# A change to a kernel

A Trainium2 kernel in raw Bass. Each change is traced through the code before it is run; then its result is given, and at the end why.

## The inputs

From the reference program:

~~~python
D_MODEL = 1024
BATCH = 1
SEQ = 256
DEPTH = 2
MEM_LEN = 256
HEAD_DIM = 64
MIX_WIDTH = 3 * D_MODEL // 4
MEM_WIDTH = D_MODEL - MIX_WIDTH
N_SB_HEADS = MIX_WIDTH // HEAD_DIM
DIFF_V_DIM = 2 * HEAD_DIM
N_DIFF_HEADS = MIX_WIDTH // DIFF_V_DIM
N_MEM_HEADS = 4
MEM_HEAD_DIM = MEM_WIDTH // N_MEM_HEADS
IN_WIDTH = 3 * MIX_WIDTH + MEM_WIDTH
ROPE_DIM = HEAD_DIM // 4
ROPE_THETA = 500000.0
BLOCK_Q = 128
D_FF_DENSE = ((8 * D_MODEL // 3 + 255) // 256) * 256
N_EXPERTS = 8
TOP_K = 2
D_FF_EXPERT = 7 * D_MODEL // 2
N_EVEN = (DEPTH + 1) // 2
N_ODD = DEPTH // 2
EPS = 1e-6
NEG_BIG = -1e30
POS_OFFSET_MAX = 4096
kernel_name = "hybrid_sb_diff_mem_moe_trunk"
_drawn_inputs = setup_inputs
def setup_inputs(seed: int = 0) -> dict:
    key = jax.random.key(seed)
    ks = jax.random.split(key, 24)
    f32 = jnp.float32
    nrm = lambda k, shape, scale: jax.random.normal(k, shape, f32) * scale
    gain = lambda k, shape: 1.0 + 0.02 * jax.random.normal(k, shape, f32)
    x = jax.random.normal(ks[0], (BATCH, SEQ, D_MODEL), f32)
    mem = jax.random.normal(ks[1], (BATCH, MEM_LEN, D_MODEL), f32)
    offset = jax.random.randint(ks[2], (BATCH, 1), 0, POS_OFFSET_MAX, dtype=jnp.int32)
    positions = (offset + jnp.arange(SEQ, dtype=jnp.int32)[None, :]).astype(jnp.int32)
    return {
        "x": x,
        "mem": mem,
        "positions": positions,
        "attn_norm": gain(ks[3], (DEPTH, D_MODEL)),
        "w_in": nrm(ks[4], (DEPTH, D_MODEL, IN_WIDTH), D_MODEL ** -0.5),
        "w_out": nrm(ks[5], (DEPTH, D_MODEL, D_MODEL), D_MODEL ** -0.5),
        "mem_norm": gain(ks[6], (D_MODEL,)),
        "w_mem_kv": nrm(ks[7], (DEPTH, D_MODEL, 2 * MEM_WIDTH), D_MODEL ** -0.5),
        "mem_q_norm": gain(ks[8], (DEPTH, MEM_HEAD_DIM)),
        "mem_k_norm": gain(ks[9], (DEPTH, MEM_HEAD_DIM)),
        "diff_q_norm": gain(ks[10], (N_ODD, HEAD_DIM)),
        "diff_k_norm": gain(ks[11], (N_ODD, HEAD_DIM)),
        "diff_lambda": nrm(ks[12], (N_ODD, 4, HEAD_DIM), 0.1),
        "diff_subln": gain(ks[13], (N_ODD, DIFF_V_DIM)),
        "ffn_norm": gain(ks[14], (DEPTH, D_MODEL)),
        "dense_w_gate_up": nrm(ks[15], (N_EVEN, D_MODEL, 2 * D_FF_DENSE), D_MODEL ** -0.5),
        "dense_w_down": nrm(ks[16], (N_EVEN, D_FF_DENSE, D_MODEL), D_FF_DENSE ** -0.5),
        "w_router": nrm(ks[17], (N_ODD, D_MODEL, N_EXPERTS), D_MODEL ** -0.5),
        "moe_w_gate_up": nrm(ks[18], (N_ODD, N_EXPERTS, D_MODEL, 2 * D_FF_EXPERT), D_MODEL ** -0.5),
        "moe_w_down": nrm(ks[19], (N_ODD, N_EXPERTS, D_FF_EXPERT, D_MODEL), D_FF_EXPERT ** -0.5),
    }
def setup_inputs(seed=0):
    import zlib
    import numpy as np
    out = dict(_drawn_inputs(seed))
    spreads = {}
    factors = {'mem_norm': 8.0,
     'mem_q_norm': 8.0,
     'mem_k_norm': 8.0,
     'diff_q_norm': 4.519,
     'diff_k_norm': 4.628,
     'diff_subln': 4.027}
    for name, (base, spread) in spreads.items():
        noise = np.random.default_rng([zlib.crc32(name.encode()), seed]).standard_normal(out[name].shape)
        drawn = base * np.exp(spread * noise) if base else spread * noise
        out[name] = __import__('jax').numpy.asarray(drawn.astype(out[name].dtype))
    for name, factor in factors.items():
        out[name] = (out[name] * factor).astype(out[name].dtype)
    return out
~~~

## The kernel

This version passes the check below. Parts that the changes do not touch are left out, as marked.

~~~python
import math
from contextlib import ExitStack
import numpy as np
import concourse.bass as bass
from concourse import mybir
ALU = mybir.AluOpType
ACT = mybir.ActivationFunctionType
AX = mybir.AxisListType
F32 = mybir.dt.float32
F32R = mybir.dt.float32r
BF16 = mybir.dt.bfloat16
I32 = mybir.dt.int32
P = 128
BANK = 512
RAW_SLOTS = 6
SPLIT_SLOTS = 3
AHEAD = 2
HEAD = 64
ROPE = HEAD // 4
ROPE_THETA = 500000.0
EPS = 1e-6
NEG_BIG = -2.0 ** 100
def build(nc, x_in, mem, positions, attn_norm, w_in, w_out, mem_norm, w_mem_kv, mem_q_norm, mem_k_norm,
          diff_q_norm, diff_k_norm, diff_lambda, diff_subln, ffn_norm, dense_w_gate_up, dense_w_down,
          w_router, moe_w_gate_up, moe_w_down, out):
    _, S, D = x_in.shape
    TILES = S // P
    KD = D // P
    MIX = 3 * D // 4
    WIN = w_in.shape[2]
    FF = dense_w_down.shape[1]
    E = w_router.shape[2]
    FE = moe_w_down.shape[2]
    HALF = BANK // 2
    SCALE = float(HEAD) ** -0.5
    LAM_INIT = 0.8 - 0.6 * math.exp(-0.3 * 1)
    BLOCK = 4 * BANK
    QKW = 2 * MIX
    NSB = MIX // HEAD
    NDIFF = MIX // (2 * HEAD)
    NMEM = (D - MIX) // HEAD
    IN_GROUPS = WIN // BANK
    FF_GROUPS = FF // HALF
    FE_GROUPS = FE // BANK
    assert TILES == 2 and MIX == 768 and WIN == 5 * BANK and FF % HALF == 0 and FE % BANK == 0 and D == 2 * BANK
    BLK_IN, BLK_OUT = [0, 0], [0, 0]
# ... lines 47 to 53 left out
    BLK_MOE = n
    GU_BLOCKS = 4 * FE_GROUPS
    DOWN_BLOCKS = FE // P // 2
    TURN_BLOCKS = GU_BLOCKS + DOWN_BLOCKS
    assert TURN_BLOCKS % RAW_SLOTS == 0 and TURN_BLOCKS % SPLIT_SLOTS == 0
    UNITS = [NSB + NMEM, NDIFF + NMEM]
    LOGIT, REST, FIRST, SECOND, MASK, PLACE1, TMP = range(7)
    MIXED = [BLK_MEM, BLK_OUT[1]]
    PIECES = 4 * (BLK_OUT[0] - BLK_MEM)
    PIECE_AT = {2: [0, 1], 3: [2, 3], **{i: [i] for i in range(4, PIECES)}}
    SPLIT_AT = [3, 7, 11, 15]
    LAG = 2
    STEP_FILLS = [{0: [("qk0", 1), ("memT", 0), ("memT", 1)], 1: [("memT", 2), ("memT", 3)], 2: [("qk0", 2)], 4: [("qk0", 3)],
# ... lines 67 to 77 left out
    FILL = {name: i for i, name in enumerate(fills)}
    FILL_MOE = len(fills)
    TURN_FILLS = 1 + FE_GROUPS + 4 + 4
    assert TURN_FILLS % 2 == 0
    GATHER_AT = [GU_BLOCKS + 3 + 2 * f for f in range(4)]
    MAX_EXTRA = TILES * S // (P + 1)
    ctx = ExitStack()
    with ctx:
        def sb(name, shape, dt=F32, to=None):
            return (to or ctx).enter_context(nc.sbuf_tensor(name, shape, dt))
        def sem(name):
            return ctx.enter_context(nc.semaphore(name))
# ... lines 90 to 104 left out
        before = sb("before", [P, P], BF16)
# ... lines 106 to 109 left out
        ident_b = sb("ident_b", [P, P], BF16)
        head_gain = sb("head_gain", [P, 2, HEAD])
        memq_gain = sb("memq_gain", [P, 2, HEAD])
        diff_gain = sb("diff_gain", [P, 2, HEAD])
        sub_gain = sb("sub_gain", [P, 2 * HEAD])
        lam4 = sb("lam4", [P, 4, HEAD])
        pos_i = sb("pos_i", [P, TILES], I32)
        norm_r = sb("norm_r", [P, 5, 3, TILES])
        stat = sb("stat", [P, 4, 3, 4])
# ... lines 119 to 125 left out
        head_r = sb("head_r", [P, 7, 2, 24])
        wr = sb("wr", [P, KD, E])
        wr_split = sb("wr_split", [P, KD, 2 * E], F32R)
        logit_t = sb("logit_t", [2 * E, S])
# ... lines 130 to 138 left out
        slot_w = sb("slot_w", [P, 1])
        with ExitStack() as here:
            proj = sb("proj", [P, TILES, WIN], to=here)
            qk_t = sb("qk_t", [P, 7, 2 * S], to=here)
            att = sb("att", [P, 2, 2 * BANK], to=here)
            keep = sb("keep", [P, 2, BANK], to=here)
            att_t = sb("att_t", [P, 2, BANK], to=here)
        with ExitStack() as here:
            h_hi = sb("h_hi", [P, FF // P, S], F32R, to=here)
            h_lo = sb("h_lo", [P, FF // P, S], F32R, to=here)
        with ExitStack() as here:
            e_hi = sb("e_hi", [P, FE // P, P], F32R, to=here)
            e_lo = sb("e_lo", [P, FE // P, P], F32R, to=here)
# ... lines 152 to 155 left out
        ps = ctx.enter_context(nc.psum_tensor("ps", [P, 8, BANK], F32))
        SPARE = 4
        OUT = 6
# ... lines 159 to 165 left out
        head_ready, head_taken = sem("head_ready"), sem("head_taken")
        small_landed, mem_landed = sem("small_landed"), sem("mem_landed")
        x_landed = [sem(f"x_landed{t}") for t in range(TILES)]
        gain_landed, consts_ready = sem("gain_landed"), sem("consts_ready")
        squares_ready, rstd_ready, nat_ready = sem("squares_ready"), sem("rstd_ready"), sem("nat_ready")
        km_copied, sums_ready, head_rstd_ready, heads_normed = (
# ... lines 172 to 186 left out
        def chain(eng, own):
            done = [0]
            def link(ins):
                done[0] += 1
                ins.then_inc(own, 1)
                eng.wait_ge(own, done[0])
            return link
        def taken(eng, f):
            eng.wait_ge(spare_taken[f % 2], f // 2 + 1)
# ... lines 196 to 202 left out
        ACC = {name: (p, sum(q == p for _, q in groups[:i])) for i, (name, p) in enumerate(groups)}
        def group_taken(eng, name):
            p, uses = ACC[name]
            eng.wait_ge(acc_taken[p], uses + 1)
        ACC_MOE = [sum(q == p for _, q in groups) for p in range(2)]
        ACC_TURN = [(FE_GROUPS + 1) // 2, FE_GROUPS // 2]
        NORMS = {"qm0": 0, "km0": 1, "km1": 2, "q": 3, "k": 4, "qm1": 5, "sub": 6}
        NORM_N = [2 * NMEM] * 3 + [2 * 2 * NDIFF] * 2 + [2 * NMEM, 2 * NDIFF]
        NORM_W = [HEAD] * 6 + [2 * HEAD]
        def score_banks(l, u, half):
            z = ps[:, u % 2 if l == 0 else 2 * (u % 2) + half, :]
            return z[:, 0:P], z[:, P:3 * P]
        def memory_scores(l, u):
            return ps[:, u % 2 * (l + 1), :]
        block = ctx.enter_context(nc.Block())
        def rows(w, k0, kn, c0, cn):
            return w[k0 * P:(k0 + kn) * P, c0:c0 + cn].rearrange("(k p) n -> p k n", p=P)
        def halves(slot):
            v = slot.rearrange("p (k h n) -> p k h n", k=4, h=2)
            return v[:, :, 0, :], v[:, :, 1, :]
# ... lines 223 to 233 left out
        def raw_count(n):
            return 16 * sum(len(dense[m]) for m in range(n % RAW_SLOTS, n + 1, RAW_SLOTS))
        RAW_MOE = [16 * (1 + sum(len(dense[m]) for m in range(s, BLK_MOE, RAW_SLOTS))) for s in range(RAW_SLOTS)]
        def wait_raw(eng, n, turn=None):
            s = n % RAW_SLOTS
            if turn is None and n < BLK_MOE:
                eng.wait_ge(raw_landed[s], raw_count(n))
            else:
                at = RAW_MOE[s] + 16 * ((n - BLK_MOE) // RAW_SLOTS)
                eng.wait_ge(raw_landed[s], at if turn is None else turn * (16 * TURN_BLOCKS // RAW_SLOTS) + at)
        @block.sync
        def _(sp):
# ... lines 246 to 248 left out
            for b, parts in enumerate(dense):
                slot = raw[:, b % RAW_SLOTS, :]
                if b >= RAW_SLOTS:
                    sp.wait_ge(lo_ready, b - RAW_SLOTS + 1)
                for h, src in parts:
                    dst = slot.rearrange("p (k n) -> p k n", n=src.shape[2]) if h is None else halves(slot)[h]
                    sp.dma_start(dst, src).then_inc(raw_landed[b % RAW_SLOTS], 16)
                if b == SPLIT_SLOTS - 1:
                    sp.dma_start(proj[:, :, 0:D], mem.rearrange("b (t p) d -> p (b t) d", p=P)).then_inc(mem_landed, 16)
            def turn_loads(i, expert):
                gate_up = moe_w_gate_up[0, bass.ds(expert, 1)].rearrange("e (k p) n -> p (e k) n", p=P)
                down = moe_w_down[0, bass.ds(expert, 1)].rearrange("e (k p) n -> p (e k) n", p=P)
                for b in range(TURN_BLOCKS):
# ... lines 262 to 264 left out
                    if b < GU_BLOCKS:
                        j, half, k = b // 4, b // 2 % 2, b % 2 * 4
                        src = gate_up[:, k:k + 4, half * FE + j * BANK:half * FE + (j + 1) * BANK]
                    else:
                        k = (b - GU_BLOCKS) * 2
                        src = down[:, k:k + 2, :]
                    sp.dma_start(slot.rearrange("p (k n) -> p k n", n=src.shape[2]), src)\
                      .then_inc(raw_landed[n % RAW_SLOTS], 16)
            with sp.Fori(0, E) as i:
                turn_loads(i, i)
            sp.wait_ge(table_ready, 1)
            turns = sp.value_load(table_i[0:1, 0:1], min_val=E, max_val=E + MAX_EXTRA)
            with sp.If(turns > E):
                with sp.Fori(E, turns) as i:
                    expert = sp.value_load(table_i[0:1, bass.ds(i - (E - 1), 1)], min_val=0, max_val=E - 1)
                    turn_loads(i, expert)
# ... lines 281 to 288 left out
        def _(pe):
            def spare(f):
                if f >= 2:
                    taken(pe, f - 2)
                return ps[:, SPARE + f % 2, :]
            def product(dst, hi, lo, slot, c0, cn, first, last):
                pe.matmul(dst, hi, w_hi[:, slot, c0:c0 + cn], start=first, stop=False)
                pe.matmul(dst, lo, w_hi[:, slot, c0:c0 + cn], start=False, stop=False)
                return pe.matmul(dst, hi, w_lo[:, slot, c0:c0 + cn], start=False, stop=last)
            def acc_free(name):
                p, uses = ACC[name]
                if uses:
                    pe.wait_ge(acc_taken[p], uses)
                return p
            def group_tile(b, b0, name, t):
                g, half = divmod(b - b0, 2)
                p = ACC[f"{name}{g}"][0]
                for kk in range(4):
                    k = 4 * half + kk
                    mm = product(ps[:, 2 * p + t, :], t_hi[:, k, t * P:(t + 1) * P], t_lo[:, k, t * P:(t + 1) * P],
                                 b % SPLIT_SLOTS, kk * BANK, BANK, k == 0, k == KD - 1)
                return mm
            def group_block(b, b0, name):
                g, half = divmod(b - b0, 2)
                if half == 0:
                    acc_free(f"{name}{g}")
                pe.wait_ge(lo_ready, b + 1)
                for t in range(TILES):
                    mm = group_tile(b, b0, name, t)
                mm.then_inc(w_used, 1)
            def wide_tile(b, b0, chunks, hi, lo, t):
                for kk in range(2):
                    k = 2 * (b - b0) + kk
                    for h in range(2):
                        mm = product(ps[:, 2 * t + h, :], hi[:, k, t * P:(t + 1) * P], lo[:, k, t * P:(t + 1) * P],
                                     b % SPLIT_SLOTS, kk * D + h * BANK, BANK, k == 0, k == chunks - 1)
                return mm
            def wide_block(b, b0, name, chunks, hi, lo):
                if b == b0:
                    for p in range(2):
                        acc_free(f"{name}{p}")
                pe.wait_ge(lo_ready, b + 1)
                for t in range(TILES):
                    mm = wide_tile(b, b0, chunks, hi, lo, t)
                    if t == 0 and 2 * (b - b0) + 2 == chunks:
                        mm.then_inc(tile0_summed, 1)
                mm.then_inc(w_used, 1)
            def fill_nat(name, f):
                bank = spare(FILL[(name, f)])
                t, c0 = f // 2, 4 * (f % 2)
                for j in range(4):
                    mm = pe.transpose(bank[:, j * P:(j + 1) * P], nat[:, t, (c0 + j) * P:(c0 + j + 1) * P], ident[:])
                mm.then_inc(fill_ready, 1)
            def first_block(name, tile_ready, b, tile_block):
                for t in range(TILES):
                    tile_ready(t)
                    fill_nat(name, 2 * t)
                    fill_nat(name, 2 * t + 1)
                    if t == 0:
                        pe.wait_ge(lo_ready, b + 1)
                    taken(pe, FILL[(name, 2 * t)])
                    mm = tile_block(t)
                mm.then_inc(w_used, 1)
            def all_taken(name):
                for f in (2, 3):
                    taken(pe, FILL[(name, f)])
# ... lines 355 to 369 left out
            def step_fill(l, name, c):
# ... lines 371 to 379 left out
                for j in range(4):
                    a, t = divmod(j, 2)
                    if name == "km":
                        src = km[:, c, t, a * P:(a + 1) * P]
                    else:
                        col = MIX * a + c * P if c < 6 else 3 * MIX + a * P
                        src = proj[:, t, col:col + P]
                    mm = pe.transpose(bank[:, j * P:(j + 1) * P], src, ident[:])
                mm.then_inc(fill_ready, 1)
            def attention(l):
# ... lines 390 to 406 left out
                        taken(pe, FILL[(f"qk{l}", 6)])
                        if u == n_mix:
                            taken(pe, FILL[("km", l)])
                        for t in range(TILES):
                            mm = pe.matmul(memory_scores(l, u)[:, t * S:(t + 1) * S],
                                           qk_t[64 * s:64 * s + 64, 6, c * S + t * P:c * S + (t + 1) * P],
                                           km_t[64 * s:64 * s + 64, l, c, :], start=True, stop=True)
                    mm.then_inc(z_ready, 1)
                def turn(u):
                    bank = spare(FILL[(f"w{l}", u)])
                    if u < n_mix:
                        pe.wait_ge(att_ready, l * NSB + u + 1)
                    else:
                        pe.wait_ge(z_taken[u % 2], (base + u) // 2 + 1)
                    for j in range(3 if u < n_mix else 4):
                        mm = pe.transpose(bank[:, j * P:(j + 1) * P], att[:, u % 2, j * P:(j + 1) * P], ident[:])
                    mm.then_inc(fill_ready, 1)
                def values(u):
                    taken(pe, FILL[(f"w{l}", u)])
                    if base + u >= 2:
                        pe.wait_ge(head_taken, base + u - 1)
                    n = HEAD * (l + 1) if u < n_mix else HEAD
                    for t in range(TILES):
                        if u < n_mix:
                            parts = [[(0, 0)], [(1, 0), (2, 1)]][t]
                            v = proj[:, :, QKW + n * u:QKW + n * (u + 1)]
                        else:
                            parts = [(2 * t, 0), (2 * t + 1, 1)]
                            v = vm[:, l, :, n * (u - n_mix):n * (u - n_mix + 1)]
                        for j, s in parts:
                            mm = pe.matmul(ps[:, OUT + u % 2, t * n:(t + 1) * n], att_t[:, u % 2, j * P:(j + 1) * P],
                                           v[:, s, :], start=(j == parts[0][0]), stop=(j == parts[-1][0]))
                    mm.then_inc(head_ready, 1)
                step_fill(l, f"qk{l}", 0)
                for s in range(U + LAG + 1):
                    for name, c in STEP_FILLS[l].get(s, []):
                        step_fill(l, name, c)
                    if l == 0 and 0 <= s - LAG < U:
                        turn(s - LAG)
                    if s < U:
                        scores(s)
                    for i in PIECE_AT.get(s, []) if l == 0 else []:
                        piece(i)
                    if l == 1 and 0 <= s - LAG < U:
                        turn(s - LAG)
                    if s > LAG:
                        values(s - LAG - 1)
            pe.wait_ge(consts_ready, 1)
            for l in range(2):
                acc_free(f"in{l}.0")
                first_block(f"xT{l}", lambda t: pe.wait_ge(nat_ready, [0, 3][l] * TILES + t + 1), BLK_IN[l],
                            lambda t: group_tile(BLK_IN[l], BLK_IN[l], f"in{l}.", t))
                for f in (1, 3):
                    taken(pe, FILL[(f"xT{l}", f)])
                for b in range(BLK_IN[l] + 1, MIXED[l]):
                    group_block(b, BLK_IN[l], f"in{l}.")
                for g in (3, 4):
                    group_taken(pe, f"in{l}.{g}")
                if l == 1:
                    pe.wait_ge(heads_normed, 6)
                attention(l)
                pe.wait_ge(head_taken, sum(UNITS[:l + 1]))
                if l == 1:
                    pe.wait_ge(heads_normed, 8)
                for p in range(2):
                    acc_free(f"out{l}.{p}")
                first_block(f"oT{l}", lambda t: None, BLK_OUT[l],
                            lambda t: wide_tile(BLK_OUT[l], BLK_OUT[l], KD, t_hi, t_lo, t))
                for b in range(BLK_OUT[l] + 1, BLK_OUT[l] + KD // 2):
                    if b == BLK_OUT[l] + 2:
                        for f in (1, 3):
                            taken(pe, FILL[(f"oT{l}", f)])
                    wide_block(b, BLK_OUT[l], f"out{l}.", KD, t_hi, t_lo)
                if l == 1:
                    pe.wait_ge(wr_ready, 1)
                    for t in range(TILES):
                        pe.wait_ge(nat_ready, 4 * TILES + t + 1)
                        fill_nat("fT1", 2 * t)
                        fill_nat("fT1", 2 * t + 1)
                        logits = ps[:, OUT, t * P:(t + 1) * P]
                        for k in range(KD):
                            if k % 4 == 0:
                                taken(pe, FILL[("fT1", 2 * t + k // 4)])
                            tokens = slice(t * P, (t + 1) * P)
                            pe.matmul(logits[0:2 * E], wr_split[:, k, :], t_hi[:, k, tokens], start=(k == 0), stop=False)
                            mm = pe.matmul(logits[0:E], wr_split[:, k, 0:E], t_lo[:, k, tokens], start=False, stop=(k == KD - 1))
                    mm.then_inc(logits_ready, 1)
                if l == 1:
                    break
                acc_free("ff0")
                first_block("fT0", lambda t: pe.wait_ge(nat_ready, 2 * TILES + t + 1), BLK_FF,
                            lambda t: group_tile(BLK_FF, BLK_FF, "ff", t))
                for f in (1, 3):
                    taken(pe, FILL[("fT0", f)])
                for b in range(BLK_FF + 1, BLK_IN[1]):
                    if b < BLK_FD:
                        group_block(b, BLK_FF, "ff")
                    else:
                        taken(pe, FILL[("hT", b - BLK_FD)])
                        wide_block(b, BLK_FD, "fd", FF // P, h_hi, h_lo)
                    j, odd = divmod(b - BLK_FF - 3, 2)
                    if odd == 0 and 0 <= j < FF_GROUPS:
                        bank = spare(FILL[("hT", j)])
                        p, uses = ACC[f"ff{j}"]
                        pe.wait_ge(acc_taken[p], uses + 1)
                        for i in range(4):
                            c, t = divmod(i, 2)
                            mm = pe.transpose(bank[:, i * P:(i + 1) * P],
# ... lines 515 to 527 left out
            def gather(f, bank):
                part = (n_hi, n_lo)[f % 2]
                for j in range(4):
                    k = f // 2 * 4 + j
                    for t in range(TILES):
                        mm = pe.matmul(bank[:, j * P:(j + 1) * P], part[:, t, k * P:(k + 1) * P], pick[:, t, :],
                                       start=(t == 0), stop=(t == TILES - 1))
                mm.then_inc(fill_ready, 1)
# ... lines 536 to 542 left out
            turns = pe.value_load(table_i[0:1, 0:1], min_val=E, max_val=E + MAX_EXTRA)
            with pe.Fori(0, turns) as i:
                def turn_taken(f):
                    n = FILL_MOE + f
                    pe.wait_ge(spare_taken[n % 2], i * (TURN_FILLS // 2) + (n // 2 + 1))
                def turn_spare(f):
                    turn_taken(f - 2)
                    return ps[:, SPARE + (FILL_MOE + f) % 2, :]
# ... lines 551 to 599 left out
                    pe.wait_ge(y_lo_ready, i * 2 + (h + 1))
                    pe.matmul(bank, pick_t[:, t, :], y_hi[:, h * BANK:(h + 1) * BANK], start=True, stop=False)
                    pe.matmul(bank, pick_t[:, t, :], y_lo[:, h * BANK:(h + 1) * BANK], start=False, stop=True)\
                      .then_inc(fill_ready, 1)
        @block.scalar
        def _(act):
            link = chain(act, act_step)
            split_at = [0]
            def split(n, turn=None):
                wait_raw(act, n, turn)
                if turn is None:
                    if n >= SPLIT_SLOTS:
                        act.wait_ge(w_used, n - SPLIT_SLOTS + 1)
                else:
                    act.wait_ge(w_used, turn * TURN_BLOCKS + (n - SPLIT_SLOTS + 1))
                act.copy(w_hi[:, n % SPLIT_SLOTS, :], raw[:, n % RAW_SLOTS, :]).then_inc(hi_ready, 1)
            def split_to(n):
                while split_at[0] < n:
                    split(split_at[0])
                    split_at[0] += 1
            def squares(s, src, t):
                if s + t:
                    act.wait_ge(squares_ready, TILES * s + t)
                act.activation(sil[:].rearrange("p a n -> p (a n)"), src[:, t, :], ACT.Square,
                               accum_out=norm_r[:, s, 0, t:t + 1]).then_inc(squares_ready, 1)
            def take_hi(f, dst, want_used=None):
                act.wait_ge(fill_ready, f + 1)
                act.copy(dst, ps[:, SPARE + f % 2, 0:BANK].rearrange("p (a n) -> p a n", a=dst.shape[1])).then_inc(fill_hi, 1)
            def take_nat(name, f):
                t, c0 = f // 2, 4 * (f % 2)
                take_hi(FILL[(name, f)], t_hi[:, c0:c0 + 4, t * P:(t + 1) * P])
            def split_nat(name):
                for f in range(4):
                    take_nat(name, f)
            def norm_and_split(s, added, name, b):
                for t in range(TILES):
                    group_taken(act, f"{added}{t}")
                    squares(s, x, t)
                    if t == 1:
                        split_to(b + SPLIT_SLOTS)
                    for f in (2 * t, 2 * t + 1):
                        take_nat(name, f)
            act.wait_ge(pool_step, 1)
            act.activation(stat[:, 0, 0, :], minus_half[:, 0:4], ACT.Square)
            for t in range(TILES):
                act.wait_ge(x_landed[t], 16)
                squares(0, x, t)
            def bcast(dst, src):
                act.dma_start(dst, src).then_inc(small_landed, 16)
            for l in range(2):
                bcast(head_gain[:, l, :], mem_k_norm[l].partition_broadcast(P))
                bcast(memq_gain[:, l, :], mem_q_norm[l].partition_broadcast(P))
            bcast(diff_gain[:, 0, :], diff_q_norm[0].partition_broadcast(P))
            bcast(diff_gain[:, 1, :], diff_k_norm[0].partition_broadcast(P))
            bcast(sub_gain[:], diff_subln[0].partition_broadcast(P))
            bcast(lam4[:], diff_lambda[0].partition_broadcast(P))
            with nc.allow_non_contiguous_dma(reason="one position a partition"):
                bcast(pos_i[:], positions.rearrange("b (t p) -> p (b t)", p=P))
            bcast(wr[:], w_router[0].rearrange("(k p) e -> p k e", p=P))
            def unit(l, u):
                n_mix, base, p = UNITS[l] - NMEM, l * UNITS[0], u % 2
                a = att[:, p, :]
                if u >= 2:
                    act.wait_ge(fill_ready, FILL[(f"w{l}", u - 2)] + 1)
                if u < n_mix and l == 0:
                    act.wait_ge(z_ready, base + u + 1)
                    act.activation(a[:, 0:3 * P], ps[:, p, 0:3 * P], ACT.Sigmoid, scale=SCALE)
                    act.activation(a[:, 3 * P:6 * P], ps[:, p, 0:3 * P], ACT.Sigmoid, scale=-SCALE)\
                       .then_inc(z_taken[p], 1)
                elif u < n_mix:
                    act.wait_ge(max_ready, NMEM * l + u + 1)
                    for half in range(2):
                        for t, (c0, c1) in enumerate([(0, P), (P, 3 * P)]):
                            v = a[:, half * 3 * P + c0:half * 3 * P + c1]
                            ins = act.activation(v, score_banks(1, u, half)[t], ACT.Exp, scale=SCALE, bias=stat[:, u % 4, 0, 2 * half + t:2 * half + t + 1],
                                                 accum_out=stat[:, u % 4, 1, 2 * half + t:2 * half + t + 1])
                    ins.then_inc(z_taken[p], 1)
                else:
                    act.wait_ge(max_ready, [u - n_mix, NMEM + u][l] + 1)
                    for t in range(TILES):
                        ins = act.activation(a[:, t * S:(t + 1) * S], memory_scores(l, u)[:, t * S:(t + 1) * S], ACT.Exp,
                                             scale=SCALE, bias=stat[:, u % 4, 0, t:t + 1], accum_out=stat[:, u % 4, 1, t:t + 1])
                    ins.then_inc(z_taken[p], 1)
            def take_weights(l, u):
                f = FILL[(f"w{l}", u)]
                act.wait_ge(fill_ready, f + 1)
                if l * UNITS[0] + u >= 2:
                    act.wait_ge(head_ready, l * UNITS[0] + u - 1)
                n = 3 * P if u < UNITS[l] - NMEM else 4 * P
                act.copy(att_t[:, u % 2, 0:n], ps[:, SPARE + f % 2, 0:n]).then_inc(spare_taken[f % 2], 1)
            def take_step_fills(l, s):
                for name, c in STEP_FILLS[l].get(s, []):
                    f = FILL[(name, c)]
                    if name == "memT":
                        take_nat(name, c)
                    elif name != "km" and c % 2 == 0:
                        act.wait_ge(fill_ready, f + 1)
                        act.copy(qk_t[:, c, :], ps[:, SPARE + f % 2, :]).then_inc(spare_taken[f % 2], 1)
            def take_memory(m):
                act.wait_ge(w_used, BLK_MEM + 2 * m + 2)
                kv = ps[:, 2:4, :]
                act.copy(km[:, m, :, :], kv[:, :, 0:4 * HEAD]).then_inc(km_copied, 1)
                act.copy(vm[:, m, :, :], kv[:, :, 4 * HEAD:8 * HEAD]).then_inc(acc_taken[1], 1)
            for l in range(2):
                if l == 0:
                    split_to(1)
                    for f in range(4):
                        take_nat("xT0", f)
                        if f % 2:
                            split_to(1 + (f + 1) // 2)
                for b in range(BLK_IN[l], MIXED[l]):
                    split_to(b + 1 + AHEAD)
                    g, half = divmod(b - BLK_IN[l], 2)
                    if l == 0 and b == 0:
                        act.wait_ge(mem_landed, 16)
                        for t in range(TILES):
                            squares(1, proj[:, :, 0:D], t)
                        act.wait_ge(nat_ready, 2 * TILES)
                    if l == 0 and b == 4:
                        act.wait_ge(small_landed, 16 * 10)
                        act.copy(wr_split[:, :, 0:E], wr[:]).then_inc(wr_hi_ready, 1)
                        act.wait_ge(lam_sums, 1)
                        act.activation(lam[:, 2:4], lam[:, 0:2], ACT.Exp).then_inc(lam_exp, 1)
                    if l == 0 and b == 6:
                        act.wait_ge(ang_ready, 1)
                        act.activation(ang[:, 4, :, :], ang[:, 2, :, :], ACT.Sin)
                        act.activation(ang[:, 5, :, :], ang[:, 3, :, :], ACT.Sin).then_inc(rope_ready, 1)
                    if half and (l == 1 or g % 2 == 0):
                        p, _ = ACC[f"in{l}.{g}"]
                        act.wait_ge(w_used, b + 1)
                        act.copy(proj[:, :, g * BANK:(g + 1) * BANK], ps[:, 2 * p:2 * p + 2, :]).then_inc(acc_taken[p], 1)
                split_to(MIXED[l] + SPLIT_SLOTS)
                f = FILL[(f"qk{l}", 0)]
                act.wait_ge(fill_ready, f + 1)
                act.copy(qk_t[:, 0, :], ps[:, SPARE + f % 2, :]).then_inc(spare_taken[f % 2], 1)
                for s in range(UNITS[l] + LAG):
                    take_step_fills(l, s)
                    if s >= LAG:
                        take_weights(l, s - LAG)
                    if s < UNITS[l]:
                        unit(l, s)
                    if l == 0 and PIECE_AT.get(s, [0])[-1] % 8 == 7:
                        take_memory(PIECE_AT[s][-1] // 8)
                    if l == 0 and s in SPLIT_AT:
                        split_to(split_at[0] + 1)
                split_nat(f"oT{l}")
                for b in range(BLK_OUT[l], BLK_OUT[l] + KD // 2):
                    split_to(b + 1 + AHEAD)
                norm_and_split([2, 4][l], f"out{l}.", f"fT{l}", BLK_OUT[l] + KD // 2)
                if l == 1:
                    break
                for b in range(BLK_FF, BLK_IN[1]):
                    split_to(b + 1 + AHEAD)
                    bb = b - BLK_FF
# ... lines 754 to 769 left out
            def take_gather(f, k):
                act.copy(g_hi[:, k:k + 4, :], ps[:, SPARE + f % 2, :].rearrange("p (a n) -> p a n", a=4))\
                   .then_inc(spare_taken[f % 2], 1)
            for f in (0, 2):
                F = FILL[("gather", f)]
# ... lines 775 to 777 left out
            turns = act.value_load(table_i[0:1, 0:1], min_val=E, max_val=E + MAX_EXTRA)
            with act.Fori(0, turns) as i:
                def filled(f):
                    act.wait_ge(fill_ready, i * TURN_FILLS + (FILL_MOE + f + 1))
# ... lines 782 to 807 left out
        def _(dve):
            link = chain(dve, dve_step)
            split_at = [0]
            def split(n, turn=None):
                if turn is None:
                    dve.wait_ge(hi_ready, n + 1)
                else:
                    dve.wait_ge(hi_ready, turn * TURN_BLOCKS + (n + 1))
                dve.tensor_tensor(w_lo[:, n % SPLIT_SLOTS, :], raw[:, n % RAW_SLOTS, :],
                                  w_hi[:, n % SPLIT_SLOTS, :].bitcast(F32), ALU.subtract).then_inc(lo_ready, 1)
            def split_to(n):
                while split_at[0] < n:
                    split(split_at[0])
                    split_at[0] += 1
            def norm(s, src, t):
                if t == 0:
                    dve.wait_ge(gain_landed, 16 * (s + 1))
                dve.wait_ge(rstd_ready, TILES * s + t + 1)
                dve.scalar_tensor_tensor(out=nat[:, t, :], in0=src[:, t, :], scalar=norm_r[:, s, 2, t:t + 1],
                                         in1=gain[:], op0=ALU.mult, op1=ALU.mult).then_inc(nat_ready, 1)
            his = [0]
            def take_lo(f, dst, hi):
                his[0] += 1
                dve.wait_ge(fill_hi, his[0])
                dve.tensor_tensor(dst, ps[:, SPARE + f % 2, 0:BANK].rearrange("p (a n) -> p a n", a=dst.shape[1]),
                                  hi.bitcast(F32), ALU.subtract).then_inc(spare_taken[f % 2], 1)
            def take_nat(name, f):
                t, c0 = f // 2, 4 * (f % 2)
                take_lo(FILL[(name, f)], t_lo[:, c0:c0 + 4, t * P:(t + 1) * P], t_hi[:, c0:c0 + 4, t * P:(t + 1) * P])
            def split_nat(name):
                for f in range(4):
                    take_nat(name, f)
            def norm_parts(name):
                heads = lambda v, w=HEAD: v.rearrange("p t (h w) -> p t h w", w=w)
                l = int(name[2]) if name[1:2] == "m" else 1
                src, g = {"km": (heads(km[:, l]), head_gain[:, l, :]),
                          "qm": (heads(proj[:, :, 3 * MIX:WIN]), memq_gain[:, l, :]),
                          "q": (heads(proj[:, :, 0:MIX]), diff_gain[:, 0, :]),
                          "k": (heads(proj[:, :, MIX:QKW]), diff_gain[:, 1, :]),
                          "su": (heads(nat[:, :, 0:MIX], 2 * HEAD), sub_gain[:])}[name[:2]]
                return NORMS[name], src, g
            def head_sums(name):
                m, src, _ = norm_parts(name)
                if m:
                    dve.wait_ge(sums_ready, m)
                _, A, N, W = src.shape
                sums = head_r[:, m, 0, 0:A * N].rearrange("p (a n) -> p a n", a=A)
                for a in range(A):
                    sq = hid[:].rearrange("p a n -> p (a n)")[:, 0:N * W].rearrange("p (n w) -> p n w", w=W)
                    link(dve.tensor_tensor(sq, src[:, a], src[:, a], ALU.mult))
                    ins = dve.tensor_reduce(sums[:, a, :], sq, AX.X, ALU.add)
                    if a < A - 1:
                        link(ins)
                ins.then_inc(sums_ready, 1)
            def head_apply(name):
                m, src, g = norm_parts(name)
                _, A, N, W = src.shape
                rstd = head_r[:, m, 1, 0:A * N].rearrange("p (a n) -> p a n", a=A)
                dve.wait_ge(head_rstd_ready, m + 1)
                for a in range(A):
                    ins = dve.tensor_tensor(src[:, a], src[:, a], rstd[:, a].unsqueeze(2).to_broadcast([P, N, W]), ALU.mult)
                    if a == A - 1:
                        link(ins)
                for a in range(A):
                    ins = dve.tensor_tensor(src[:, a], src[:, a], g.unsqueeze(1).to_broadcast([P, N, W]), ALU.mult)
                ins.then_inc(heads_normed, 1)
            def norm_and_split(s, added, order, name, b):
# ... lines 875 to 897 left out
            def lambda_sums():
                dve.wait_ge(small_landed, 16 * 10)
                link(dve.tensor_tensor(hid[:, 0, 0:HEAD], lam4[:, 0, :], lam4[:, 1, :], ALU.mult))
                link(dve.tensor_tensor(hid[:, 0, HEAD:2 * HEAD], lam4[:, 2, :], lam4[:, 3, :], ALU.mult))
                dve.tensor_reduce(lam[:, 0:2], hid[:, 0, 0:2 * HEAD].rearrange("p (a n) -> p a n", a=2), AX.X, ALU.add)\
                   .then_inc(lam_sums, 1)
                dve.wait_ge(lam_sums, 1)
            def lambda_end():
                dve.wait_ge(wr_hi_ready, 1)
                dve.tensor_tensor(wr_split[:, :, E:2 * E], wr[:], wr_split[:, :, 0:E].bitcast(F32), ALU.subtract).then_inc(wr_ready, 1)
                dve.wait_ge(lam_exp, 1)
                link(dve.tensor_tensor(lam[:, 4:5], lam[:, 3:4], lam[:, 2:3], ALU.subtract))
                link(dve.tensor_scalar(lam[:, 4:5], lam[:, 4:5], -LAM_INIT, None, ALU.add))
                link(dve.tensor_scalar(sub_gain[:], sub_gain[:], 1.0 - LAM_INIT, None, ALU.mult))
            def turn_by_position():
                dve.wait_ge(heads_normed, 5)
# ... lines 914 to 931 left out
            def unit(l, u):
                n_mix, base, p = UNITS[l] - NMEM, l * UNITS[0], u % 2
                a = att[:, p, :]
                tiles = [(0, P), (P, 3 * P)]
                if u < n_mix and l == 0:
                    dve.wait_ge(z_taken[p], u // 2 + 1)
                    for t, (c0, c1) in enumerate(tiles):
                        kp = a[:, 3 * P + c0:3 * P + c1][:, ::-1]
                        ins = dve.tensor_tensor_scan(keep[:, p, c0 + 2 * t:c1 + 2 * t][:, ::-1], kp, kp, 1.0, ALU.mult, ALU.bypass)
                    link(ins)
                    for t, (c0, c1) in enumerate(tiles):
                        ins = dve.tensor_tensor(a[:, c0:c1], a[:, c0:c1], keep[:, p, c0 + 2 * t + 1:c1 + 2 * t + 1], ALU.mult)
                    ins.then_inc(att_ready, 1)
                elif u < n_mix:
                    dve.wait_ge(z_ready, base + u + 1)
                    mx = stat[:, u % 4, 0, :]
                    z = ps[:, 2 * p:2 * p + 2, :]
                    for t, (c0, c1) in enumerate(tiles):
                        ins = dve.tensor_reduce(mx[:, t:3 + t:2], z[:, :, c0:c1], AX.X, ALU.max)
                    link(ins)
                    ins = dve.tensor_scalar(mx, mx, -SCALE, None, ALU.mult)
                    ins.then_inc(max_ready, 1)
                else:
                    dve.wait_ge(z_ready, base + u + 1)
                    link(dve.tensor_reduce(stat[:, u % 4, 0, 0:TILES], memory_scores(l, u).rearrange("p (t n) -> p t n", t=TILES),
                                           AX.X, ALU.max))
                    dve.tensor_scalar(stat[:, u % 4, 0, 0:TILES], stat[:, u % 4, 0, 0:TILES], -SCALE, None, ALU.mult).then_inc(max_ready, 1)
# ... lines 959 to 986 left out
            def take_step_fills(l, s):
                for name, c in STEP_FILLS[l].get(s, []):
                    f = FILL[(name, c)]
                    if name == "memT":
                        take_nat(name, c)
                    elif name == "km" or c % 2:
                        dst = km_t[:, c].rearrange("p c s -> p (c s)") if name == "km" else qk_t[:, c, :]
                        dve.wait_ge(fill_ready, f + 1)
                        dve.tensor_copy(dst, ps[:, SPARE + f % 2, :]).then_inc(spare_taken[f % 2], 1)
            for l in range(2):
                if l == 0:
# ... lines 998 to 1082 left out
            R = lambda a: route[:, a]
# ... lines 1084 to 1092 left out
            for a in range(2):
                src, onehot = (LOGIT, FIRST) if a == 0 else (REST, SECOND)
                link(dve.tensor_reduce(gap[:, 2 + a, :], R(src), AX.X, ALU.max))
                link(dve.tensor_tensor(R(TMP), R(src), wide(gap[:, 2 + a, :]), ALU.is_equal))
                link(dve.tensor_tensor(R(TMP), R(TMP), down8, ALU.mult))
                link(dve.tensor_reduce(gap[:, 4, :], R(TMP), AX.X, ALU.min))
# ... lines 1099 to 1116 left out
            def make_pick(col, waited=True):
                dve.tensor_copy(turn_cw[:].unsqueeze(2), turn_w[:, :, col])
                for t in range(TILES):
                    ins = dve.tensor_scalar(pick[:, t, :], slot_row[:], turn_slot[:, t, col], None, ALU.is_equal)
                ins.then_inc(pick_ready, 1)
# ... lines 1122 to 1146 left out
            def take_gather(f, k):
                dve.tensor_copy(g_lo[:, k:k + 4, :], ps[:, SPARE + f % 2, :].rearrange("p (a n) -> p a n", a=4))\
                   .then_inc(spare_taken[f % 2], 1)
            for f in (1, 3):
                F = FILL[("gather", f)]
# ... lines 1152 to 1156 left out
            HI_MOE, SIL_MOE = his[0], FF_GROUPS
            with dve.Fori(0, turns) as i:
                def filled(f):
                    dve.wait_ge(fill_ready, i * TURN_FILLS + (FILL_MOE + f + 1))
                    return FILL_MOE + f
# ... lines 1162 to 1183 left out
                        take_gather(filled(1 + FE_GROUPS + f), 2 * (f - 1))
                    if b < TURN_BLOCKS - 1:
                        split(BLK_MOE + b + SPLIT_SLOTS, i)
                for h in range(2):
                    if h == 0:
                        dve.wait_ge(y0_summed, i + 1)
                    else:
                        dve.wait_ge(w_used, i * TURN_BLOCKS + (BLK_MOE + TURN_BLOCKS))
                    dve.tensor_scalar(sil[:, h, :], ps[:, OUT + h, :], slot_w[:], None, ALU.mult).then_inc(y_scaled, 1)
                for h in range(2):
                    dve.wait_ge(y_hi_ready, i * 2 + (h + 1))
                    dve.tensor_tensor(y_lo[:, h * BANK:(h + 1) * BANK], sil[:, h, :], y_hi[:, h * BANK:(h + 1) * BANK].bitcast(F32),
                                      ALU.subtract).then_inc(y_lo_ready, 1)
                for f in range(4):
                    h, t = divmod(f, 2)
                    if f == 2:
                        split(BLK_MOE + TURN_BLOCKS - 1 + SPLIT_SLOTS, i)
                    n = filled(5 + FE_GROUPS + f)
                    xs = x[:, t, h * BANK:(h + 1) * BANK]
                    dve.tensor_tensor(xs, xs, ps[:, SPARE + n % 2, :], ALU.add).then_inc(spare_taken[n % 2], 1)
        @block.gpsimd
        def _(pool):
            link = chain(pool, pool_step)
            gains = [attn_norm[0], mem_norm, ffn_norm[0], attn_norm[1], ffn_norm[1]]
            def load_gain(s):
                if s:
                    pool.wait_ge(nat_ready, TILES * s)
                pool.dma_start(gain[:], gains[s].partition_broadcast(P)).then_inc(gain_landed, 16)
            def rsqrt(dst, src, width, n):
                link(pool.tensor_scalar(dst, src, 1.0 / width, EPS, ALU.mult, ALU.add))
                return pool.tensor_tensor(dst, dst, minus_half[:, 0:n], ALU.pow)
            def norm_rstd(s):
                if s:
                    load_gain(s)
                for t in range(TILES):
                    pool.wait_ge(squares_ready, TILES * s + t + 1)
                    rsqrt(norm_r[:, s, 2, t:t + 1], norm_r[:, s, 0, t:t + 1], D, 1).then_inc(rstd_ready, 1)
            def head_rstd(name):
                m = NORMS[name]
                pool.wait_ge(sums_ready, m + 1)
                n = NORM_N[m]
                rsqrt(head_r[:, m, 1, 0:n], head_r[:, m, 0, 0:n], NORM_W[m], n).then_inc(head_rstd_ready, 1)
            load_gain(0)
            link(pool.memset(minus_half[:], -0.5))
            link(pool.memset(ident[:], 0.0))
            link(pool.affine_select(out=ident[:], in_=ident[:], compare_op=ALU.not_equal, fill=1.0, base=0,
                                    pattern=[[-1, P]], channel_multiplier=1))
            link(pool.memset(ones[:], 1.0))
            link(pool.affine_select(out=before[:], in_=ones[:], compare_op=ALU.is_ge, fill=0.0, base=-1,
                                    pattern=[[1, P]], channel_multiplier=-1))
            link(pool.memset(hide[:], 0.0))
            for l in range(2):
                link(pool.affine_select(out=hide[:, l, :], in_=hide[:, l, :], compare_op=ALU.is_ge, fill=NEG_BIG, base=l - 1,
                                        pattern=[[-1, P]], channel_multiplier=1))
            link(pool.tensor_copy(hide_b[:], hide[:]))
            link(pool.tensor_copy(ident_b[:], ident[:]))
            link(pool.iota(slot_row[:], pattern=[[1, P]], base=0, channel_multiplier=0, allow_small_or_imprecise_dtypes=True))
            link(pool.iota(down_row[:], pattern=[[1, E]], base=-E, channel_multiplier=0, allow_small_or_imprecise_dtypes=True))
            for j in range(ROPE // 2):
                link(pool.memset(inv_freq[:, :, j], float(np.float32(ROPE_THETA ** (-2 * j / ROPE)))))
            pool.memset(table[:], 0.0).then_inc(consts_ready, 1)
            norm_rstd(0)
            norm_rstd(1)
            pool.wait_ge(small_landed, 16 * 10)
            A = lambda a: ang[:, a]
            two_pi = 2 * math.pi
            parts = [6.28125, float(np.float32(two_pi - 6.28125).astype(np.float16))]
            parts.append(two_pi - sum(parts))
            link(pool.tensor_copy(A(1)[:, :, 0], pos_i[:]))
            link(pool.tensor_tensor(A(0), inv_freq[:], A(1)[:, :, 0:1].to_broadcast([P, TILES, ROPE // 2]), ALU.mult))
            link(pool.tensor_scalar(A(1), A(0), 1.0 / two_pi, None, ALU.mult))
            link(pool.tensor_copy(ang_i[:], A(1)))
            link(pool.tensor_copy(A(1), ang_i[:]))
            for part in parts:
                link(pool.tensor_scalar(A(2), A(1), -part, None, ALU.mult))
                link(pool.tensor_tensor(A(0), A(0), A(2), ALU.add))
            def into_range(v):
                for op, bound, back in ((ALU.is_lt, -math.pi, two_pi), (ALU.is_gt, math.pi, -two_pi)):
                    link(pool.tensor_scalar(A(4), v, bound, back, op, ALU.mult))
                    link(pool.tensor_tensor(v, v, A(4), ALU.add))
                return pool.tensor_scalar(v, v, 3.1415925, -3.1415925, ALU.min, ALU.max)
            link(pool.tensor_copy(A(2), A(0)))
            link(into_range(A(2)))
            link(pool.tensor_scalar(A(3), A(2), math.pi / 2, None, ALU.add))
            into_range(A(3)).then_inc(ang_ready, 1)
            head_rstd("qm0")
            head_rstd("km0")
            norm_rstd(2)
            norm_rstd(3)
            for name in ("km1", "q", "k", "qm1", "sub"):
                head_rstd(name)
            norm_rstd(4)
            pool.wait_ge(n_hi_ready, 1)
            pool.tensor_tensor(n_lo[:], nat[:], n_hi[:].bitcast(F32), ALU.subtract).then_inc(n_ready, 1)
_INS = ["x", "mem", "positions", "attn_norm", "w_in", "w_out", "mem_norm", "w_mem_kv", "mem_q_norm", "mem_k_norm",
        "diff_q_norm", "diff_k_norm", "diff_lambda", "diff_subln", "ffn_norm", "dense_w_gate_up", "dense_w_down",
        "w_router", "moe_w_gate_up", "moe_w_down"]
def kernel(**inputs):
    import concourse.bacc as _bacc
    from concourse.bass_utils import run_bass_kernel_spmd as _run
    nc = _bacc.Bacc("TRN2", target_bir_lowering=False, num_devices=1, dynamic_dma_scratch_size=4096)
    arrays, args = {}, []
    for name in _INS:
        a = np.ascontiguousarray(inputs[name])
        arrays[f"in_{name}"] = a
        args.append(nc.dram_tensor(f"in_{name}", a.shape, mybir.dt.from_np(a.dtype), kind="ExternalInput").ap())
    out = nc.dram_tensor("out_x", inputs["x"].shape, F32, kind="ExternalOutput").ap()
    build(nc, *args, out)
    r = _run(nc, [arrays], core_ids=[0])
    return r.results[0]["out_x"]
~~~

## The check

Each version is built for the chip and then run in the instruction-level simulator with its race detector on. The run must end, and the outputs must be finite and agree with the reference within bounds. A version can fail by a data race, a semaphore race, a deadlock, NaN or inf, wrong values, a read of memory that it has not written, or a refusal by the build. The simulator fills memory that was never written with NaN and refuses most reads of bytes that still belong to an earlier tile.

## Change 1, to the kernel above

~~~diff
--- before.py
+++ after.py
@@ -451,7 +451,6 @@
                         turn(s - LAG)
                     if s > LAG:
                         values(s - LAG - 1)
-            pe.wait_ge(consts_ready, 1)
             for l in range(2):
                 acc_free(f"in{l}.0")
                 first_block(f"xT{l}", lambda t: pe.wait_ge(nat_ready, [0, 3][l] * TILES + t + 1), BLK_IN[l],
@@ -464,6 +463,8 @@
                     group_taken(pe, f"in{l}.{g}")
                 if l == 1:
                     pe.wait_ge(heads_normed, 6)
+                if l == 0:
+                    pe.wait_ge(consts_ready, 1)
                 attention(l)
                 pe.wait_ge(head_taken, sum(UNITS[:l + 1]))
                 if l == 1:
@@ -644,18 +645,6 @@
             for t in range(TILES):
                 act.wait_ge(x_landed[t], 16)
                 squares(0, x, t)
-            def bcast(dst, src):
-                act.dma_start(dst, src).then_inc(small_landed, 16)
-            for l in range(2):
-                bcast(head_gain[:, l, :], mem_k_norm[l].partition_broadcast(P))
-                bcast(memq_gain[:, l, :], mem_q_norm[l].partition_broadcast(P))
-            bcast(diff_gain[:, 0, :], diff_q_norm[0].partition_broadcast(P))
-            bcast(diff_gain[:, 1, :], diff_k_norm[0].partition_broadcast(P))
-            bcast(sub_gain[:], diff_subln[0].partition_broadcast(P))
-            bcast(lam4[:], diff_lambda[0].partition_broadcast(P))
-            with nc.allow_non_contiguous_dma(reason="one position a partition"):
-                bcast(pos_i[:], positions.rearrange("b (t p) -> p (b t)", p=P))
-            bcast(wr[:], w_router[0].rearrange("(k p) e -> p k e", p=P))
             def unit(l, u):
                 n_mix, base, p = UNITS[l] - NMEM, l * UNITS[0], u % 2
                 a = att[:, p, :]
@@ -703,6 +692,18 @@
             for l in range(2):
                 if l == 0:
                     split_to(1)
+                    def bcast(dst, src):
+                        act.dma_start(dst, src).then_inc(small_landed, 16)
+                    for l in range(2):
+                        bcast(head_gain[:, l, :], mem_k_norm[l].partition_broadcast(P))
+                        bcast(memq_gain[:, l, :], mem_q_norm[l].partition_broadcast(P))
+                    bcast(diff_gain[:, 0, :], diff_q_norm[0].partition_broadcast(P))
+                    bcast(diff_gain[:, 1, :], diff_k_norm[0].partition_broadcast(P))
+                    bcast(sub_gain[:], diff_subln[0].partition_broadcast(P))
+                    bcast(lam4[:], diff_lambda[0].partition_broadcast(P))
+                    with nc.allow_non_contiguous_dma(reason="one position a partition"):
+                        bcast(pos_i[:], positions.rearrange("b (t p) -> p (b t)", p=P))
+                    bcast(wr[:], w_router[0].rearrange("(k p) e -> p k e", p=P))
                     for f in range(4):
                         take_nat("xT0", f)
                         if f % 2:
@@ -1228,6 +1229,7 @@
             link(pool.memset(ident[:], 0.0))
             link(pool.affine_select(out=ident[:], in_=ident[:], compare_op=ALU.not_equal, fill=1.0, base=0,
                                     pattern=[[-1, P]], channel_multiplier=1))
+            norm_rstd(0)
             link(pool.memset(ones[:], 1.0))
             link(pool.affine_select(out=before[:], in_=ones[:], compare_op=ALU.is_ge, fill=0.0, base=-1,
                                     pattern=[[1, P]], channel_multiplier=-1))
@@ -1242,7 +1244,6 @@
             for j in range(ROPE // 2):
                 link(pool.memset(inv_freq[:, :, j], float(np.float32(ROPE_THETA ** (-2 * j / ROPE)))))
             pool.memset(table[:], 0.0).then_inc(consts_ready, 1)
-            norm_rstd(0)
             norm_rstd(1)
             pool.wait_ge(small_landed, 16 * 10)
             A = lambda a: ang[:, a]
~~~

### Trace

**Step 1. The diff in order.**
- Hunks 1 and 2 (PE): `pe.wait_ge(consts_ready, 1)` moves from before the layer loop to just before `attention(0)`. It touches `ident` and the semaphore `consts_ready`.
- Hunks 3 and 4 (ScalarE): `bcast` and its ten DMAs, with their loop `for l in range(2)`, move from before `unit` into the layer loop's `if l == 0:` branch, after `split_to(1)`. They touch `head_gain`, `memq_gain`, `diff_gain`, `sub_gain`, `lam4`, `pos_i`, `wr`, `small_landed` and the Python name `l`.
- Hunks 5 and 6 (Pool): `norm_rstd(0)` moves up to just after the linked `affine_select` on `ident`. It touches `norm_r`, `minus_half`, `squares_ready`, `rstd_ready` and `pool_step`.

**Step 2. Does PE read `ident` before it is written?** The first PE reads are the transposes in `fill_nat("xT0", 0)`, after `tile_ready(0)`, which is `nat_ready >= 1`. That increment comes from the DVE `norm(0, ...)`, which waits for `rstd_ready >= 1`. Pool raises `rstd_ready` in `norm_rstd(0)`. In Pool's program the `ident` memset and `affine_select` are both wrapped in `link`, which does `ins.then_inc(own, 1)` and then `eng.wait_ge(own, done[0])`. The wait stands before `norm_rstd(0)`, so the constant is complete before `rstd_ready` rises. The chain of three semaphores orders it, and removing the early `consts_ready` wait leaves these reads safe.

**Step 3. Is the Pool move sound by itself?** `load_gain(0)` is issued first, and `norm_rstd(0)` skips `load_gain` because `s` is 0. Its `pow` reads `minus_half`, whose memset was linked as `pool_step` 1. The statistic and `tensor_scalar` use `norm_r[:, 0, ...]`, guarded by `squares_ready >= 1` and then `>= 2`. Each `rsqrt` adds one linked increment, and `done` advances in Python order with it, so the later thresholds shift consistently. ScalarE's `act.wait_ge(pool_step, 1)` is met by the first linked memset, and that memset precedes the wait on `squares_ready`. ScalarE needs `x_landed` and `pool_step` only, so there is no cycle between the two engines here.

**Step 4. The ten DMAs.** Two per pass of `for l in range(2)` give four; adding the two `diff_gain`, `sub_gain`, `lam4`, `pos_i` and `wr` gives ten. The full count is 160, and the waits ask for `16 * 10`. The destinations are unchanged. The DMAs are issued after `split(0)`, which waits only on `raw_landed[0]`. That delays them and does not block them.

**Step 5. What does the moved loop do to `l`?** The new text reads, inside `for l in range(2):` and `if l == 0:`, another `for l in range(2):`. Both loops are in the body of the same Python function `_(act)`, so they bind the same name. The inner loop ends with `l = 1`. The outer iterator assigns `l` again only at its next pass. Everything in the first pass after the inner loop therefore runs with `l = 1`. The old place of the loop was before the outer one, where the leftover value was overwritten.

**Step 6. ScalarE's program as built.** The branch `if l == 0:` has already been entered, so `take_nat("xT0", f)` for f = 0..3 and `split_to(2)`, `split_to(3)` are emitted. Next comes `for b in range(BLK_IN[l], MIXED[l])`, now with `BLK_IN[1]` and `MIXED[1] = BLK_OUT[1]`. The first trip calls `split_to(BLK_IN[1] + 3)`, which emits all the splits from block 3 on, through layer 0 and the dense feed-forward. All code guarded by `l == 0` in that loop vanishes: the `mem_landed` wait and the two `squares(1, ...)`, the `wr_split` copy with `wr_hi_ready`, the `lam` exponent, and the `Sin` pair with `rope_ready`. The layer 0 copies into `proj` with their `acc_taken` increments vanish too, and so do layer 0's `unit`, `take_weights` and `take_memory`. At `if l == 1: break` the outer loop ends after this one pass, so no second pass makes them good.

**Step 7. Could Python or the build stop first?** The names `in1.g`, `qk1`, `oT1`, `out1.` and `fT1` all exist, since the original second pass used them. `split_to` accepts any larger target. Nothing printed raises an error there.

**Step 8. The queues at run time.** ScalarE finishes `squares(0, x, 0)` and `squares(0, x, 1)`, leaving `squares_ready` at 2. Pool runs `norm_rstd(0)`, raises `rstd_ready` to 2, sets `consts_ready`, and enters `norm_rstd(1)`. After the gain load it waits for `squares_ready >= 3`. The only increments are in `squares`, and the next call ScalarE holds is in `norm_and_split(4, "out1.", ...)`, far behind the splits.

PE takes block 0 and block 1 into group `in0.0`. ScalarE splits n = 3 at `w_used >= 1` and n = 4 at `w_used >= 2`. With two accumulator pairs and five layer 0 groups, some group must reuse the pair of `in0.0` and wait in `acc_free` for `acc_taken`. The copy that raises it after `in0.0` was ScalarE's layer 0 copy (`half and g % 2 == 0`), which is no longer emitted. PE stops there at the latest. `w_used` then stays too low for one of ScalarE's splits, which needs `w_used >= n - 2`, and ScalarE stops as well. The DVE cannot help: `norm(1, ...)` waits for `rstd_ready >= 3`, which Pool does not give. Parts of the DVE layer code are left out, but no DVE line can raise `squares_ready` for ScalarE's missing calls.

**Step 9. Could a race or bad value be met before the stop?** The instructions up to there are the old ones in the old order: the xT0 fills with `fill_ready`/`fill_hi`, then splits guarded by `w_used` and `raw_landed`. The raw slot refills still wait on `lo_ready`. The `small_landed` readers still wait for 160. No unordered pair appears in the printed lines of this prefix.

**Step 10. Weighing.** The moved `consts_ready` wait and the moved `norm_rstd(0)` are closed by `link` and the `rstd_ready` to `nat_ready` chain. The rebinding of `l` is certain on every schedule: Pool waits for `squares_ready >= 3`, PE waits for `acc_taken`, and ScalarE waits for `w_used`. The forecast is a deadlock early in layer 0.

Verdict before the run: it deadlocks (chance of passing: 2 in 100).

### Result

The version deadlocked.

~~~text
DeadlockException: Deadlock detected!
simulate(): machine quiescent with 60 timeline(s) still parked — deadlock:
  core 0 I-1044: parked on SemWait { wait: SyncWait { sync_type: semaphore, id: 107, ant_name: Some("lo_ready"), wait_mode: sem_ge_imm, wait_value: Some(4), wait_reg: None }, receive_overhead_ns: 29 }
  core 0 I-1061: parked on DeviceA
~~~

## Trying a fix

Step 5 found it: the moved loop rebinds `l`. `lo_ready` at 4 fits PE's block 3 or SP's block 9; the message, cut at `DeviceA`, names no engine. The DVE likely stops behind Step 8's `rstd_ready` wait. The loop needs its own name.

~~~diff
--- before.py
+++ after.py
@@ -695,7 +695,7 @@
                     def bcast(dst, src):
                         act.dma_start(dst, src).then_inc(small_landed, 16)
-                    for l in range(2):
-                        bcast(head_gain[:, l, :], mem_k_norm[l].partition_broadcast(P))
-                        bcast(memq_gain[:, l, :], mem_q_norm[l].partition_broadcast(P))
+                    for layer in range(2):
+                        bcast(head_gain[:, layer, :], mem_k_norm[layer].partition_broadcast(P))
+                        bcast(memq_gain[:, layer, :], mem_q_norm[layer].partition_broadcast(P))
                     bcast(diff_gain[:, 0, :], diff_q_norm[0].partition_broadcast(P))
                     bcast(diff_gain[:, 1, :], diff_k_norm[0].partition_broadcast(P))
~~~

With its own loop name, `l` stays 0 through ScalarE's first pass, so the `squares(1, ...)` calls, the layer 0 copies and the second pass are emitted again. The ten DMAs still total 160 and precede every wait for it. The remaining risk is a left-out reader of a Pool constant that relied on `norm_rstd(0)` standing after `consts_ready`; the printed PE reads before `attention(0)` need only `ident`, so a pass is likely. Chance of passing: 91 in 100.

The patched version passed the check.

The run confirms that the name is the fault: the patch cures it and gives up nothing of the change. It was one run in the simulator, not on a chip, and none of the three moves is proven alone. The DVE's stop was a guess at left-out lines. The forecast's "precede every wait for it" follows for ScalarE from queue order, and for Pool from `squares_ready >= 3` in `norm_rstd(1)`, an increment that ScalarE makes after issuing the DMAs. For the DVE it is not shown, since the call of `lambda_sums` is left out. A wait reached early would only last longer, because in the printed lines nothing that the DVE raises stands before the DMAs.

## Why change 1 failed

The deciding rule is Python's name binding, read from the code: a `for` does not open a scope, so the inner loop leaves its last value in the outer loop's name until the next pass. Before the change, the outer loop's first assignment overwrote that leftover value. A chip would hang as well, since the increments are absent from the program; the Trainium skill's "Debugging Trainium Hangs" lists unsatisfiable semaphore waits as a cause.

The trace in hindsight. Step 5 decided it, with step 6 listing the lost layer 0 work and step 8 the `squares_ready >= 3` stop.

Step 10 says "PE waits for `acc_taken`". Since `lo_ready` never reaches 4, PE cannot pass block 3 and likely parks there, before any third group. Step 8's looser "at the latest" stands.

Step 3 says ScalarE "needs `x_landed` and `pool_step` only". `squares(0, x, 1)` also waits for `squares_ready` 1, which ScalarE raises itself, so no cycle follows.

Step 8 rests partly on the left-out `groups` list; the DVE's order is left out too. The patched version keeps the moved `consts_ready` wait and the earlier `norm_rstd(0)`, so together they pass in the simulator, in line with steps 2 and 3.

Step 9 says the instructions before the stop are "the old ones in the old order". The ten DMAs and `norm_rstd(0)` have moved, and ScalarE's missing layer 0 calls change its order after `split_to(3)`.

To carry over. When a Python loop that emits instructions is moved inside another loop of the same function, compare the loop variable names and follow the outer name through the rest of the pass.
